# A change to a kernel

A Trainium2 kernel in raw Bass. Each change is traced through the code before it is run; then its result is given, and at the end why.

## The inputs

From the reference program:

~~~python
D_MODEL = 1024
BATCH = 1
SEQ = 256
DEPTH = 2
CTX_LEN = 256
GRID_W = 64
EPS = 1e-6
SSM_WIDTH = 512
SSM_GROUP = 16
SSM_GROUPS = SSM_WIDTH // SSM_GROUP
SSM_STATE = 64
DT_MIN = 0.001
DT_MAX = 0.1
RET_WIDTH = 512
RET_HEADS = 4
RET_HEAD_DIM = RET_WIDTH // RET_HEADS
RET_CHUNK = 128
ROPE_BASE = 10000.0
PEER_HEADS = 8
PEER_NKEYS = 128
PEER_EXPERTS = PEER_NKEYS * PEER_NKEYS
PEER_DKEY = 128
PEER_TOPK = 16
PEER_BLOCK = 128
IN_COLS = SSM_WIDTH + 4 * RET_WIDTH + 2 * D_MODEL
IN_SPLITS = (SSM_WIDTH, SSM_WIDTH + RET_WIDTH, SSM_WIDTH + 2 * RET_WIDTH,
             SSM_WIDTH + 3 * RET_WIDTH, SSM_WIDTH + 4 * RET_WIDTH,
             SSM_WIDTH + 4 * RET_WIDTH + D_MODEL)
kernel_name = "hybrid_s5_retention_peer_diffusion_trunk"
~~~

The reference program's inputs, by name, type and shape:

~~~text
x: float32 [1, 256, 1024]
c: float32 [1, 1024]
ctx: float32 [1, 256, 1024]
c_ctx: float32 [1024]
w_mod: float32 [2, 1024, 6144]
b_mod: float32 [2, 6144]
norm1_g: float32 [2, 1024]
norm2_g: float32 [2, 1024]
w_in: float32 [2, 1024, 4608]
ssm_B_re: float32 [2, 32, 64, 16]
ssm_B_im: float32 [2, 32, 64, 16]
ssm_C_re: float32 [2, 32, 16, 64]
ssm_C_im: float32 [2, 32, 16, 64]
ssm_D: float32 [2, 512]
ssm_lam_re_f: float32 [2, 32, 64]
ssm_lam_im_f: float32 [2, 32, 64]
ssm_log_dt_f: float32 [2, 32]
ssm_lam_re_b: float32 [2, 32, 64]
ssm_lam_im_b: float32 [2, 32, 64]
ssm_log_dt_b: float32 [2, 32]
w_ssm_glu: float32 [2, 512, 2048]
ret_decay_f: float32 [2, 4]
ret_decay_b: float32 [2, 4]
w_ret_up: float32 [2, 512, 1024]
w_out: float32 [2, 1024, 1024]
peer_w_q: float32 [2, 1024, 1024]
peer_sub_keys: float32 [2, 8, 2, 128, 64]
peer_u: float32 [2, 16384, 1024]
peer_v: float32 [2, 16384, 1024]
final_norm_g: float32 [1024]
~~~

## The kernel

This version passes the check below. Parts that the changes do not touch are left out, as marked.

~~~python
import math
from contextlib import ExitStack
import concourse.bass as bass
import numpy as np
from concourse import mybir
P = 128
DM = 1024
KD = DM // P
CTX, SEQ = 256, 256
TL = CTX + SEQ
DEPTH = 2
SSM = 512
NT = 16
CT = SSM // P
RH = 4
GRID_W = 64
EPS = 1e-6
NH, NK, TOPK = 8, 128, 16
# ... lines 19 to 24 left out
FRONT_UNITS = 6
# ... lines 26 to 29 left out
F32R = mybir.dt.float32r
BF16 = mybir.dt.bfloat16
I32 = mybir.dt.int32
U32 = mybir.dt.uint32
# ... lines 34 to 40 stand in the diff
C_N = 757
NG, T8 = 32, 8
NC = TL // T8
M_T, M_COS, M_SIN, M_N = 0, NC, NC + SEQ, NC + 2 * SEQ
# ... lines 45 to 56 left out
for _l in range(DEPTH):
    STAGES += [("norm1", _l, 0), ("front", _l, 0), ("s5", _l, 0), ("ret", _l, 0), ("merge", _l, 0)]
# ... lines 59 to 82 left out
def units_of(stage):
    return {"mod": EARLY, "front": FRONT_UNITS + LATE * (stage[1] == 0), "s5": 4 * S5_ITER, "ret": DIST_UNIT,
# ... lines 85 to 91 left out
BASE = first_units()
# ... lines 93 to 117 left out
class Chain:
    def __init__(self, eng, sem):
        self.eng, self.sem, self.n, self.extra = eng, sem, 0, None
    def value(self):
        return self.n if self.extra is None else self.extra + self.n
    def link(self, ins):
        self.mark(ins)
        self.eng.wait_ge(self.sem, self.value())
    def mark(self, ins):
        ins.then_inc(self.sem, 1)
        self.n += 1
# ... lines 129 to 133 left out
def build_program(nc, a, until=None):
    stages = STAGES if until is None else STAGES[:until]
    ctx = ExitStack()
    with ctx:
        def sb(name, shape, dt=F32, on=ctx):
            return on.enter_context(nc.sbuf_tensor(name, shape, dt))
        def sem(name):
            return ctx.enter_context(nc.semaphore(name))
# ... lines 142 to 151 left out
        cst = sb("cst", [P, C_N])
        par = sb("par", [P, N_N])
        s5p = sb("s5p", [P, 6, LANES])
        lg = sb("lg", [P, DEPTH * 2 * RH])
# ... lines 156 to 164 left out
        mcol = sb("mcol", [P, 48], on=mix)
# ... lines 166 to 177 left out
        kT = sb("kT", [P, RH, TL], on=mix)
# ... lines 179 to 190 left out
        qT, gT, gsT, grT = pj[:, 0:4, :], pj[:, 4:8, :], pj[:, 8:16, :], pj[:, 16:24, :]
        sub = ExitStack()
# ... lines 193 to 196 left out
        sub = ExitStack()
# ... lines 198 to 201 left out
        sub = ExitStack()
# ... lines 203 to 229 left out
        sub = ExitStack()
        decay = sb("decay", [P, RH, 2, 512], on=sub)
        dtmp = sb("dtmp", [P, RH, 512], on=sub)
# ... lines 233 to 238 stand in the diff
        mL = sb("mL", [P, KD, TL], F32R, on=sub)
        sub.close()
        sub = ExitStack()
# ... lines 242 to 315 left out
        ps = ctx.enter_context(nc.psum_tensor("ps", [P, 8, 512], F32))
# ... lines 317 to 325 left out
        dve_own, act_own = sem("dve_own"), sem("act_own")
        cond_zero, cond_ready, mod_row, mod_col, mod_done = sem("cond_zero"), sem("cond_ready"), sem("mod_row"), sem("mod_col"), sem("mod_done")
        mod_out = sem("mod_out")
# ... lines 329 to 333 left out
        u2_ps, u2_copied, s_ps, s_taken, hx_ready = (
            sem("u2_ps"), sem("u2_copied"), sem("s_ps"), sem("s_taken"), sem("hx_ready"))
# ... lines 336 to 338 left out
        proj_out = sem("proj_out")
        phase_ready, table_ready = sem("phase_ready"), sem("table_ready")
        nth_ready = sem("nth_ready")
# ... lines 342 to 349 stand in the diff
        qr_ready, score_out, score_ready = sem("qr_ready"), sem("score_out"), sem("score_ready")
        exp_in, exp_out, pick_ready, pick_ps, pick_col = (
            sem("exp_in"), sem("exp_out"), sem("pick_ready"), sem("pick_ps"), sem("pick_col"))
# ... lines 353 to 369 left out
        ident = cst[:, C_ID:C_ID + P]
        hL = pj[:, 0:KD, 0:CTX]
        iota = cst[:, C_IOTA:C_IOTA + P]
        eps = cst[:, C_EPS:C_EPS + 1]
# ... lines 374 to 383 left out
        def slot(u, k, n):
            return ring[:, u % RING, 0:k * n].rearrange("p (k n) -> p k n", n=n)
# ... lines 386 to 409 left out
        def _(sp):
            sp.dma_start(cst[:, :], a["consts"]).then_inc(const_in, 16)
            sp.dma_start(par[:, :], a["params"]).then_inc(const_in, 16)
            sp.dma_start(xT[:, :, :], a["x_t"]).then_inc(const_in, 16)
            def load(u, src, i=None, per=0):
# ... lines 415 to 421 left out
                sp.dma_start(ring[:, u % RING, 0:w], src).then_inc(unit_in[u % RING], 16)
# ... lines 423 to 430 left out
            def load_in(l, k, i=None):
                e, n = BASE[("experts", l, 0)] + k, units_before(("experts", l, 0)) + k - RING
                if i is not None:
                    sp.wait_ge(a_ready, i * RING + (n + 1))
                    src = a["experts"][l, bass.ds(i * RING + k, 1)].rearrange("o p n -> (o p) n")
                else:
# ... lines 437 to 440 left out
                    src = a["experts"][l, k]
                sp.dma_start(ring[:, e % RING, 0:DM], src[:, 0:DM]).then_inc(u_in[e % RING], 16)
            def load_out(l, k, i=None):
                e = BASE[("experts", l, 0)] + k
                sp.wait_ge(used[e % RING], e // RING if i is None else i + e // RING)
                src = a["experts"][l, k] if i is None else a["experts"][l, bass.ds(i * RING + k, 1)].rearrange("o p n -> (o p) n")
                sp.dma_start(ring[:, e % RING, DM:2 * DM], src[:, DM:2 * DM]).then_inc(unit_in[e % RING], 16)
# ... lines 448 to 462 left out
            for st in stages:
# ... lines 464 to 475 left out
                elif kind == "s5":
                    def taps(i):
# ... lines 478 to 482 left out
                        for b in range(T8):
                            src = scratch.rearrange("(j r) g x -> r g j x", j=4)[0:16, :, :, 16 * b:16 * b + P]
                            dst = mk[16 * b:16 * b + 16, :, :].rearrange("p (g j) x -> p g j x", g=2)
                            sp.dma_start(dst, src).then_inc(m_in, 16)
# ... lines 487 to 503 left out
                elif kind == "route":
# ... lines 505 to 508 left out
                    half = next_mod(st)
# ... lines 510 to 543 left out
        def _(pool):
# ... lines 545 to 548 left out
            for st in stages:
# ... lines 550 to 592 left out
                elif kind == "ret" and l == 0:
                    pool.wait_ge(proj_out, 18)
                    pool.dma_start(xT[:, :, :], a["x_t"]).then_inc(x_again, 16)
        @block.tensor
        def _(pe):
            pe.wait_ge(const_in, 48)
            def mm(out, w, x, start, stop, **k):
                return pe.matmul(out, w, x, start=start, stop=stop, **k)
# ... lines 601 to 625 left out
            for st in stages:
# ... lines 627 to 640 left out
                elif kind == "front":
                    for k in range(FRONT_UNITS):
                        f = u + front_at(l, k)
                        arrived(pe, f)
                        if k >= 2:
                            pe.wait_ge(proj_out, 18 * l + k - 1)
                        b = 2 * (k % 2)
                        high, low = front_high_at(k), elo[:, f % RING, :]
                        pe.wait_ge(fwh_ready, FRONT_UNITS * l + k + 1)
                        if k < 4:
# ... lines 651 to 656 left out
                            if k == 0:
                                for part in range(3):
                                    if part == 1:
                                        pe.wait_ge(fwl_ready, FRONT_UNITS * l + 1)
# ... lines 661 to 667 left out
                            else:
                                pe.wait_ge(fwl_ready, FRONT_UNITS * l + k + 1)
# ... lines 670 to 673 left out
                        else:
                            pe.wait_ge(fwl_ready, FRONT_UNITS * l + k + 1)
# ... lines 676 to 682 left out
                        if l == 0:
                            if k == 1:
                                pe.wait_ge(proj_out, 1)
# ... lines 686 to 689 left out
                elif kind == "s5":
                    lo, hi = layer_width(l)
                    w_ = hi - lo
                    pe.wait_ge(proj_out, 18 * l + FRONT_UNITS)
                    def chunks(i):
                        n = 4 * l + i
                        pe.wait_ge(ys_ready, max(n - 1, 0))
# ... lines 697 to 702 left out
                    def weights(i, c):
                        n = 4 * l + i
                        pe.wait_ge(q_ready, n + 1)
                        if c == 0:
                            pe.wait_ge(s_taken, n)
# ... lines 708 to 735 left out
                    def read(i):
# ... lines 737 to 739 left out
                        for g in range(4):
                            for k in range(3):
                                for h_ in range(2):
                                    q = 4 * h_ + g
                                    w_, x_ = (u2[:, 0, q, :], mk[:, q, :]) if k == 0 else (hx[:, k - 1, q, :], gk[:, k - 1, q, 0:P])
                                    last = mm(ps[HALF * h_:HALF * h_ + HALF, 6, g * P:g * P + P], w_, x_, k == 0, k == 2)
                        last.then_inc(yn_ps, 1)
                    def columns(i):
# ... lines 748 to 751 left out
                        else:
                            pe.wait_ge(ys_ready, n)
                        for t in range(T8):
                            for h_ in range(2):
                                last = mm(ps[HALF * h_:HALF * h_ + HALF, 7, NC * t:NC * t + NC], ynat[:, t, :],
                                          ident[:, NC * h_:NC * h_ + NC], True, True)
                        last.then_inc(yt_ps, 1)
                    def side(k, i):
                        v = u + 4 * i + 1 + k
                        arrived(pe, v)
                        pe.wait_ge(proj_out, 18 * l + FRONT_UNITS + 3 * i + max(k - 1, 0))
                        b = 2 * (k % 2)
                        w = slot(v, 2 * KD, P)
# ... lines 765 to 768 left out
                        for j in range(2):
                            for c in range(KD):
                                if l:
                                    last = mm(ps[:, b + j, 0:w_], w[:, j * KD + c, :], hL[:, c, :],
                                              c == 0, c == KD - 1)
                                else:
                                    high, low = side_high_at(3 * i + k), elo[:, v % RING, :]
                                    s_ = slice((j * KD + c) * P, (j * KD + c + 1) * P)
                                    mm(ps[:, b + j, :], high[:, s_], hHi[:, c, :], c == 0, False)
# ... lines 778 to 783 stand in the diff
                    pe.wait_ge(mod_out, 1)
                    taps(0)
                    weights(0, 1)
                    for i in range(S5_ITER):
                        ahead = i + 1 < S5_ITER
# ... lines 789 to 793 left out
                        if ahead:
                            chunks(i + 1)
                        if not l:
                            side(1, i)
                        if ahead:
                            arrived(pe, u + 4 * (i + 1))
# ... lines 800 to 805 stand in the diff
                        if ahead:
                            weights(i + 1, 1)
                        side(2, i)
                        if ahead and not l:
# ... lines 810 to 825 stand in the diff
                        ob = ps[:, 6 + hd % 2, :]
                        for t in range(4):
                            last = mm(ob[:, CTX:TL], vN[:, t, hd * P:(hd + 1) * P], sd[:, hd % 2, t, :], t == 0, t == 3)
                        if lo == 0:
                            for t in range(2):
                                last = mm(ob[:, 0:CTX], vN[:, t, hd * P:(hd + 1) * P], sd[:, hd % 2, 4 + t, :],
# ... lines 832 to 838 stand in the diff
                            last = mm(ps[:, b + t // 2, (t % 2) * 256:(t % 2) * 256 + 256], kT[:, hd, t * P:(t + 1) * P],
                                      qT[:, hd, CTX:TL], True, True)
                        if lo == 0:
                            for t in range(2):
                                last = mm(ps[:, b + 2, t * 256:t * 256 + 256], kT[:, hd, t * P:(t + 1) * P],
                                          qT[:, hd, 0:CTX], True, True)
# ... lines 845 to 863 stand in the diff
                    def products(j, parts):
                        high, low = weights_of(j)
                        for part in parts:
                            xL = gL if part == 2 else uL
                            for c in range(CT):
                                s_ = slice((4 * part + c) * P, (4 * part + c + 1) * P)
                                o, xh, xl = ps[:, 2 * part + j % 2, 0:w_], ugH[:, CT * (part // 2) + c, lo:hi], xL[:, c, lo:hi]
                                if j == 0 and part == 2 and c % 2 == 0:
                                    pe.wait_ge(gl_ready, 2 * l + c // 2 + 1)
                                mm(o, high[:, s_], xh, c == 0, False)
                                mm(o, low[:, s_], xh, False, False)
                                last = mm(o, high[:, s_], xl, False, c == CT - 1)
# ... lines 876 to 883 stand in the diff
                        pe.wait_ge(m_ready, KD * l + j - 1)
                        products(j, (0, 1, 2))
                    for j in range(OUT_UNITS):
# ... lines 887 to 890 left out
                        for t in range(2):
                            o = ps[:, out_bank(j) + t, 0:w_]
                            for c in range(KD):
                                s_ = slice((t * KD + c) * P, (t * KD + c + 1) * P)
                                if j + t == 0:
                                    pe.wait_ge(ml_ready, KD * l + c + 1)
                                mm(o, high[:, s_], mH[:, c, 0:w_], c == 0, False)
                                mm(o, low[:, s_], mH[:, c, 0:w_], False, False)
                                last = mm(o, high[:, s_], mL[:, c, 0:w_], False, c == KD - 1)
                        last.then_inc(used[v % RING], 1)
                elif kind == "route":
                    p = passes_before(st)
                    def queries(k, u=u, p=p, h=h):
# ... lines 904 to 906 left out
                        w = slot(u + k, 2 * KD, P)
                        for j in range(2):
                            for c in range(KD):
                                if k + j == 0:
                                    pe.wait_ge(h_ready, KD * norms_before(("norm2", l, h)) + c + 1)
                                last = mm(ps[:, k % 2, j * 256:j * 256 + 256], w[:, j * KD + c, :], h2T[:, c, :],
                                          c == 0, c == KD - 1)
                        last.then_inc(used[(u + k) % RING], 1)
                    def scores(k, p=p):
# ... lines 916 to 918 left out
                        for tb in range(2):
                            for j in range(2):
                                last = mm(ps[:, 2 + 2 * (k % 2) + tb, j * 256:j * 256 + 256],
# ... lines 922 to 934 left out
                    half = next_mod(st)
                    if half is not None:
                        pe.wait_ge(cond_ready, 2 + half)
# ... lines 938 to 972 left out
                elif kind == "experts":
# ... lines 974 to 986 left out
                    def up(k, i):
                        v = u + k
                        pe.wait_ge(ulo_ready, i * RING + (ub + k + 1))
                        hi, lo_ = ehi[:, k % 2, :], elo[:, v % RING, 0:DM]
# ... lines 991 to 997 left out
                    def down(k, i, end=False):
# ... lines 999 to 1001 left out
                        hi, lo_ = ehi[:, 2 + k % 2, :], elo[:, v % RING, DM:2 * DM]
# ... lines 1003 to 1046 left out
        def _(act):
            own = Chain(act, act_own)
# ... lines 1049 to 1056 left out
            def stddev(st, rs, w):
                n = norms_before(st)
                act.wait_ge(mean_ready, n + 1)
                act.activation(rs[:, 0:w], ps[:, mean_bank(st), 0:w], ACT.Sqrt, bias=eps).then_inc(std_ready, 1)
            def shifted(st, dst, w, lo, row):
                n = norms_before(st)
                for k in range(KD):
                    act.wait_ge(h_scaled, KD * n + k + 1)
                    for hf in range(w // 256):
# ... lines 1066 to 1068 left out
                        src = d if row else scaled(st[1], k, s)
# ... lines 1070 to 1096 left out
            for st in stages:
                kind, l, h = st
                u = BASE[st]
                if kind == "mod":
# ... lines 1101 to 1105 left out
                    act.activation(sp_(S_DT), par[:, N_LAM + 128:N_LAM + 192], ACT.Exp).then_inc(s5_lam, 1)
# ... lines 1107 to 1109 left out
                    act.activation(sp_(S_COS), sp_(S_T2), ACT.Sin, scale=-1.0,
                                   bias=cst[:, C_HPI:C_HPI + 1]).then_inc(s5_trig, 1)
# ... lines 1112 to 1129 left out
                elif kind == "front":
# ... lines 1131 to 1136 left out
                    act.activation(r8[:, :], s5p[:, S_LR, l * NG:(l + 1) * NG], ACT.Exp, scale=8.0).then_inc(pow_trig, 1)
                    for k in range(FRONT_UNITS):
                        unit_used(act, u + front_at(l, k))
                        b = 2 * (k % 2)
                        if k < 4:
                            src = ps[:, b:b + 2, :].rearrange("p b (t c) -> p (b t) c", c=256)
                            if k < 2:
                                dst = unat[:, 16 * k:16 * k + 16, :, :].rearrange("p g r c -> p r g c")
                                src = src.rearrange("p r (g c) -> p r g c", c=16)
                            else:
                                dst = vN[:, :, (k - 2) * 256:(k - 1) * 256]
                        else:
                            dst, src = kT[:, 2 * k - 8:2 * k - 6, :], ps[:, b:b + 2, :]
                        if k == 0:
                            act.activation(dst[:, 0:2, :, :], ps[:, 0:2, 0:256].rearrange("p r (g c) -> p r g c", c=16), ACT.Copy)
                            act.activation(dst[:, 2:4, :, :], ps[:, 6:8, 0:256].rearrange("p r (g c) -> p r g c", c=16), ACT.Copy
                                           ).then_inc(proj_out, 1)
                        else:
                            act.activation(dst, src, ACT.Copy).then_inc(proj_out, 1)
# ... lines 1156 to 1162 left out
                    if l == 0:
                        act.wait_ge(mod_col, 2)
                        act.activation(mcol[:, :], ps[:, 6, 2 * 2 * KD:2 * 5 * KD], ACT.Copy).then_inc(mod_out, 1)
                elif kind == "s5":
                    lo, hi = layer_width(l)
                    w_ = hi - lo
                    def tables(i):
# ... lines 1170 to 1173 left out
                        own.link(act.activation(cos, phase[:, :, 0:16], ACT.Abs))
                        act.activation(cos, cos, ACT.Sin, scale=-TWO_PI_IN,
                                       bias=cst[:, C_HPI:C_HPI + 1])
                        act.activation(tab[:, 1, :, :].rearrange("p g (a b) -> p (g a) b", b=16), phase[:, :, 0:16], ACT.Sin, scale=TWO_PI_IN
# ... lines 1178 to 1183 left out
                    def taps_out(i):
# ... lines 1185 to 1187 left out
                        src = ps[:, 6, :].rearrange("p (g x) -> p g x", g=2)[:, :, 0:240]
                        act.activation(kbar[:, :, :], src, ACT.Copy).then_inc(k_copied, 1)
# ... lines 1190 to 1202 left out
                    def columns_out(i):
                        n = 4 * l + i
                        act.wait_ge(yt_ps, n + 1)
                        act.activation(uT[:, i, :].rearrange("p (c t) -> p c t", t=T8),
                                       ps[:, 7, :].rearrange("p (t c) -> p c t", t=T8), ACT.Copy).then_inc(ys_ready, 1)
                    def side_out(k, i):
                        unit_used(act, u + 4 * i + 1 + k)
                        b = 2 * (k % 2)
                        act.activation(pj[:, 6 * i + 2 * k:6 * i + 2 * k + 2, lo:hi], ps[:, b:b + 2, 0:w_],
                                       ACT.Copy).then_inc(proj_out, 1)
                        n = 3 * i + k + 2
                        if not l and n < 12:
# ... lines 1215 to 1220 stand in the diff
                    weights_out(0, 0)
                    taps_out(0)
                    weights_out(0, 1)
# ... lines 1224 to 1227 left out
                    for i in range(S5_ITER):
                        ahead = i + 1 < S5_ITER
# ... lines 1230 to 1233 left out
                        if ahead:
# ... lines 1235 to 1238 left out
                        if ahead and not l:
                            weights_out(i + 1, 0)
                        columns_out(i)
                        if ahead and l:
                            weights_out(i + 1, 0)
# ... lines 1244 to 1262 stand in the diff
                        merge_high(l, n)
                    act.wait_ge(proj_out, 18 * (l + 1))
                    act.activation(gT[:, :, lo:hi], gT[:, :, lo:hi], ACT.Silu).then_inc(gates_on, 1)
                    def copied(hd):
                        act.wait_ge(o_ps, l * RH + hd + 1)
                        act.activation(oT[:, hd, lo:hi], ps[:, 6 + hd % 2, lo:hi], ACT.Copy).then_inc(o_copied, 1)
                    def squared(half):
                        act.wait_ge(o_copied, RH * l + 2 * half + 2)
                        s_ = slice(2 * half, 2 * half + 2)
                        act.activation(osq[:, s_, lo:hi], oT[:, s_, lo:hi], ACT.Square).then_inc(osq_ready, 1)
# ... lines 1273 to 1279 stand in the diff
                    copied(2)
                    deviation(0)
                    copied(3)
                    squared(1)
                    deviation(1)
                    def out_high(half):
                        act.wait_ge(yr_ready, 2 * l + half + 1)
# ... lines 1287 to 1294 stand in the diff
                    def m_high(j):
                        act.wait_ge(m_ready, KD * l + j + 1)
                        act.activation(mH[:, j, 0:w_], mT[:, j, 0:w_], ACT.Copy).then_inc(mh_ready, 1)
                    act.wait_ge(yr_ready, 2 * (l + 1))
# ... lines 1299 to 1309 left out
                elif kind == "route":
# ... lines 1311 to 1316 left out
                    if l == DEPTH - 1:
                        act.wait_ge(h_ready, KD * (norms_before(("norm2", l, h)) + 1))
                        act.activation(h2d[:, :, :].rearrange("p c (s t) -> p c s t", s=2),
                                       h2T[:, :, 192:256].unsqueeze(2).to_broadcast([P, KD, 2, 64]), ACT.Copy
# ... lines 1321 to 1332 left out
                    half = next_mod(st)
                    if half is not None:
                        filled(cond1, 2 + half)
# ... lines 1336 to 1342 left out
                    act.activation(best[:, :, :, :], best[:, :, :, :], ACT.Exp).then_inc(exp_out, 1)
# ... lines 1344 to 1361 left out
                elif kind == "gates":
                    gb, ng = groups_before(st), dense_tokens(l) // 4
                    _, idxT, gate, _, _, _ = peer_tiles(l)
                    def columns(n):
                        count(act, gate_ps, gb + n + 2)
                        b, m = 4 + n % 4, n // 2
                        src = ps[:, b:b + 2, :].rearrange("p b (t n) -> p n b t", n=NK)
                        if l:
                            dst = gate[:, :, 4 * n:4 * n + 8].rearrange("p n (b t) -> p n b t", b=2)
                            act.activation(dst, src, ACT.Copy).then_inc(gate_ready, 2)
# ... lines 1372 to 1390 left out
                elif kind == "experts":
# ... lines 1392 to 1407 left out
                    def gathered(n, i):
# ... lines 1409 to 1411 left out
                        act.activation(gw[:, at], ga[:, at], ACT.Copy, scale=gval[:, from_]).then_inc(gw_ready, 1)
# ... lines 1413 to 1437 left out
        def _(dve):
            own = Chain(dve, dve_own)
# ... lines 1440 to 1458 left out
            def mod_tables(l, s0, s1, src, n_done):
                dve.wait_ge(mod_col, n_done)
                b = par[:, N_BMOD + 48 * l + KD * s0:N_BMOD + 48 * l + KD * s1].unsqueeze(2).to_broadcast([P, KD * (s1 - s0), 2])
                last = v.tensor_tensor(modT[:, l, s0:s1, :, :].rearrange("p s k c -> p (s k) c"),
                                       src.rearrange("p (a c) -> p a c", c=2), b, ALU.add)
                for n in range(2):
                    if s0 <= 3 * n + 1 < s1:
                        link(last)
                        g = par[:, N_G + 16 * l + 8 * n:N_G + 16 * l + 8 * n + 8].unsqueeze(2).to_broadcast([P, 8, 2])
                        link(v.tensor_scalar(gain[:, l, n, :, :], modT[:, l, 3 * n + 1, :, :], 1.0, None, ALU.add))
                        last = v.tensor_tensor(gain[:, l, n, :, :], gain[:, l, n, :, :], g, ALU.mult)
                last.then_inc(mod_done, 1)
                dve.wait_ge(mod_done, n_done)
            def front_low(l, k):
                r = (BASE[("front", l, 0)] + front_at(l, k)) % RING
                dve.wait_ge(fwh_ready, FRONT_UNITS * l + k + 1)
# ... lines 1475 to 1483 left out
            for st in stages:
# ... lines 1485 to 1574 left out
                elif kind == "s5":
                    lo, hi = layer_width(l)
# ... lines 1577 to 1640 left out
                    def states(i):
# ... lines 1642 to 1655 left out
                        v.tensor_tensor(x[1][:, :, 1:NC], sr, sin, ALU.mult).then_inc(s_taken, 1)
                        dve.wait_ge(s_taken, n + 1)
# ... lines 1658 to 1679 left out
                    for i in range(S5_ITER):
                        ahead, early = i + 1 < S5_ITER, l > 0 and i > 0
                        if ahead and early:
# ... lines 1683 to 1688 left out
                        if ahead:
# ... lines 1690 to 1695 left out
                        if ahead:
                            skip(i + 1)
                elif kind == "ret":
                    lo, hi = layer_width(l)
                    dist = slot(u, 4, 512)
                    arrived(dve, u)
                    dve.wait_ge(ys_ready, 4 * (l + 1))
                    for hd in range(RH):
                        b = (2 * l + 1) * RH + hd
                        last = v.tensor_scalar(dtmp[:, hd, :], dist[:, 1, :], lg[:, b:b + 1], None, ALU.mult)
                    link(last)
                    for hd in range(RH):
                        f = 2 * l * RH + hd
                        last = v.scalar_tensor_tensor(decay[:, hd, 0, :], dist[:, 0, :], lg[:, f:f + 1], dtmp[:, hd, :],
                                                      ALU.mult, ALU.add)
                    last.then_inc(decay_arg, 1)
                    for j, src in enumerate((qT, kT)):
# ... lines 1713 to 1719 stand in the diff
                        dve.wait_ge(roped, 2 * l + j + 1)
                    dve.wait_ge(decay_ready, l + 1)
# ... lines 1722 to 1728 stand in the diff
                        if hd >= 2:
                            dve.wait_ge(o_ps, l * RH + hd - 1)
                        for g, (bank, which) in enumerate(((0, 1), (1, 0), (2, 0))[:3 if lo == 0 else 2]):
                            last = v.scalar_tensor_tensor(
                                sd[:, hd % 2, 2 * g:2 * g + 2, :].rearrange("p a t -> p (a t)"), ps[:, b + bank, :],
                                scale, decay[:, hd, which, :], ALU.mult, ALU.mult)
                        last.then_inc(sd_ready, 1)
                        if hd == 1:
                            dve.wait_ge(uh_ready, l + 1)
                            v.tensor_tensor(uL[:, :, lo:hi], uT[:, :, lo:hi], ugH[:, 0:CT, lo:hi].bitcast(F32), ALU.subtract
# ... lines 1739 to 1760 stand in the diff
                    def m_low(j):
                        dve.wait_ge(mh_ready, KD * l + j + 1)
                        v.tensor_tensor(mL[:, j, 0:w_], mT[:, j, 0:w_], mH[:, j, 0:w_].bitcast(F32), ALU.subtract).then_inc(ml_ready, 1)
                    dve.wait_ge(gates_on, 2 * l + 2)
                    for j in range(MERGE_UNITS):
                        dve.wait_ge(sg_ready, KD * l + j + 1)
                        unit_used(dve, u + j)
                        own.mark(v.tensor_tensor(mt1[:, j % 2, 0:w_], ps[:, j % 2, 0:w_], sgb[:, j % 2, 0:w_], ALU.mult))
                        link(v.tensor_tensor(mt2[:, j % 2, 0:w_], ps[:, 4 + j % 2, 0:w_], grT[:, j, lo:hi], ALU.mult))
                        link(v.tensor_tensor(mt1[:, j % 2, 0:w_], mt1[:, j % 2, 0:w_], gsT[:, j, lo:hi], ALU.mult))
# ... lines 1771 to 1777 left out
                    for j in range(OUT_UNITS):
# ... lines 1779 to 1781 left out
                        for t in range(2):
                            for side in range(lo // CTX, 2):
                                k = 2 * j + t
                                xs = xT[:, k, CTX * side:CTX * side + 256]
                                last = v.scalar_tensor_tensor(
                                    xs, ps[:, out_bank(j) + t, CTX * side - lo:CTX * side - lo + 256],
                                    modT[:, l, 2, k, side:side + 1], xs, ALU.mult, ALU.add)
                        last.then_inc(x_ready, 1)
                elif kind == "route":
# ... lines 1791 to 1794 left out
                    for hd in range(NH + 1):
# ... lines 1796 to 1815 left out
                        if key:
                            one, two = top[:, :, 2 * hd, :], top[:, :, 2 * hd + 1, :]
                            for r0, r1, cols, at in CAND_ROWS:
                                n_, shape = (r1 - r0) * cols, [P, 2, r1 - r0, cols]
# ... lines 1820 to 1888 left out
                    half = next_mod(st)
# ... lines 1890 to 1909 left out
                elif kind == "experts":
# ... lines 1911 to 1934 left out
                    def step(k, i, ahead, first=0):
# ... lines 1936 to 1958 left out
                        parts = ((slice(128, 192), slice(0, 64)), (slice(0, 128), slice(64, 192))) if l else (
                            (slice(0, 384), slice(0, 384)),)
# ... lines 1961 to 1963 left out
                        if ahead:
                            u_low(k + 2, i)
                    def turns(first, n):
                        with dve.Fori(0, n) as i:
                            own.loop(i, 2 * RING)
                            for k in range(RING):
                                step(k, i, True, first)
                            own.end(n)
# ... lines 1972 to 1984 left out
                    for k in range(KD):
# ... lines 1986 to 1990 left out
                        for side in range(l, 2):
                            xs = xT[:, k, CTX * side:CTX * side + 256]
                            y_ = ps[:, 4 + k // 2, (k % 2) * 256:(k % 2) * 256 + 256] if l else ps[:, k, CTX * side:CTX * side + 256]
                            last = v.scalar_tensor_tensor(xs, y_, modT[:, l, 5, k, side:side + 1], xs, ALU.mult, ALU.add)
                        last.then_inc(x_ready, 1)
def constants():
# ... lines 1997 to 2003 stand in the diff
            c[k + 32, C_PERM + k] = -1.0
        else:
            c[k - 32, C_PERM + k] = 1.0
# ... lines 2007 to 2009 left out
    for lanes, drive, out in ((slice(0, HALF), k, k + 1), (slice(HALF, P), 7 - k, 8 - k)):
# ... lines 2011 to 2015 left out
    c[:, C_EPS] = EPS
# ... lines 2017 to 2019 left out
    c[:, C_HPI] = np.float32(1.5707962)
# ... lines 2021 to 2100 left out
~~~

## The check

Each version is built for the chip and then run in the instruction-level simulator with its race detector on. The run must end, and the outputs must be finite and agree with the reference within bounds. A version can fail by a data race, a semaphore race, a deadlock, NaN or inf, wrong values, a read of memory that it has not written, or a refusal by the build. The simulator fills memory that was never written with NaN and refuses most reads of bytes that still belong to an earlier tile. The race detector takes semaphore waits and drains, with what follows from them, as order. Queue order serves between TensorE's matmuls and transposes, except in the row-tile case below; on another engine it does not order a compute instruction's write after an earlier compute instruction's read, whatever the distance. It also counts as data races, when nothing orders them, two engines on one PSUM bank and 32-partition quadrant, reads included; two matmuls from different row tiles of one tiling mode into one bank and quadrant; and two Pool instructions in which different Q7 cores both read or both write the same 16 partitions, the cores being counted from each operand's start partition. A wait on an engine's compute instruction covers its earlier compute instructions. Most reads of SBUF or PSUM bytes last written under another tensor's name are refused, padding included.

## Change 1, to the kernel above

~~~diff
--- before.py
+++ after.py
@@ -34,7 +34,7 @@
 ALU = mybir.AluOpType
 ACT = mybir.ActivationFunctionType
 AX_X = mybir.AxisListType.X
-C_ID, C_ONES_D, C_ONES_H, C_IOTA, C_PERM, C_I16, C_EPS, C_HPI = 0, 128, 256, 384, 512, 640, 656, 657
+C_ID, C_ONES_D, C_STRIP, C_IOTA, C_PERM, C_I16, C_EPS, C_HPI = 0, 128, 256, 384, 512, 640, 656, 657
 C_SEL = 658
 C_POW, C_DIAG = 660, 677
 C_PAIR = 693
@@ -233,6 +233,7 @@
         sd = sb("sd", [P, 2, 6, 256], on=sub)
         oT = sb("oT", [P, RH, TL], on=sub)
         osq = sb("osq", [P, RH, TL], on=sub)
+        orow = sb("orow", [8, 2, P], on=sub)
         mwH = sb("mwH", [P, 2, SLOT], F32R, on=sub)
         sub.close()
         sub = ExitStack()
@@ -342,8 +343,8 @@
         rope_ps, roped = sem("rope_ps"), sem("roped")
         decay_arg, decay_ready = sem("decay_arg"), sem("decay_ready")
         score_ps, sd_ready, o_ps, o_copied = sem("score_ps"), sem("sd_ready"), sem("o_ps"), sem("o_copied")
-        osq_ready, omean_ready, ostd_ready, yr_ready, ys_ready = (
-            sem("osq_ready"), sem("omean_ready"), sem("ostd_ready"), sem("yr_ready"), sem("ys_ready"))
+        osq_ready, omean_ready, ostd_ready, orstd_ready, obc_ready, yr_ready, ys_ready = (
+            sem("osq_ready"), sem("omean_ready"), sem("ostd_ready"), sem("orstd_ready"), sem("obc_ready"), sem("yr_ready"), sem("ys_ready"))
         uh_ready, ul_ready, gh_ready, gl_ready = sem("uh_ready"), sem("ul_ready"), sem("gh_ready"), sem("gl_ready")
         mwh_ready, mwl_ready, mh_ready, ml_ready = sem("mwh_ready"), sem("mwl_ready"), sem("mh_ready"), sem("ml_ready")
         gates_on, sg_ready, m_ready, x_ready = sem("gates_on"), sem("sg_ready"), sem("m_ready"), sem("x_ready")
@@ -778,6 +779,16 @@
                                     mm(ps[:, b + j, :], low[:, s_], hHi[:, c, :], False, False)
                                     last = mm(ps[:, b + j, :], high[:, s_], hLo0[:, c, :], False, c == KD - 1)
                         last.then_inc(used[v % RING], 1)
+                    def rotated():
+                        pe.wait_ge(s_taken, 4 * (l + 1))
+                        pe.wait_ge(proj_out, 18 * l + FRONT_UNITS + 2)
+                        for j, src in enumerate((qT, kT)):
+                            if j:
+                                pe.wait_ge(ys_ready, 4 * (l + 1))
+                            for hd in range(RH):
+                                last = mm(ps[:, 4 + 2 * j + hd // 2, (hd % 2) * 256:(hd % 2) * 256 + 256],
+                                          cst[:, C_PERM:C_PERM + P], src[:, hd, CTX:TL], True, True)
+                            last.then_inc(rope_ps, 1)
                     chunks(0)
                     arrived(pe, u)
                     weights(0, 0)
@@ -800,6 +811,8 @@
                         if ahead and not l:
                             weights(i + 1, 0)
                         columns(i)
+                        if not ahead:
+                            rotated()
                         if ahead and l:
                             weights(i + 1, 0)
                             taps(i + 1)
@@ -810,16 +823,10 @@
                             taps(i + 1)
                 elif kind == "ret":
                     lo = layer_width(l)[0]
-                    pe.wait_ge(proj_out, 18 * (l + 1))
-                    for j, src in enumerate((qT, kT)):
-                        for hd in range(RH):
-                            last = mm(ps[:, 2 * j + hd // 2, (hd % 2) * 256:(hd % 2) * 256 + 256],
-                                      cst[:, C_PERM:C_PERM + P], src[:, hd, CTX:TL], True, True)
-                        last.then_inc(rope_ps, 1)
+                    pe.wait_ge(proj_out, 18 * (l + 1) - 1)
                     pe.wait_ge(roped, 2 * (l + 1))
                     pe.wait_ge(ys_ready, 4 * (l + 1))
                     def outs(hd):
-                        b = 3 * (hd % 2)
                         pe.wait_ge(sd_ready, l * RH + hd + 1)
                         if hd >= 2:
                             pe.wait_ge(o_copied, l * RH + hd - 1)
@@ -832,7 +839,9 @@
                                           t == 0, t == 1)
                         last.then_inc(o_ps, 1)
                     for hd in range(RH):
-                        b = 3 * (hd % 2)
+                        b = 3 * ((hd + 1) % 2)
+                        if hd == 1:
+                            pe.wait_ge(proj_out, 18 * (l + 1))
                         if hd >= 2:
                             pe.wait_ge(sd_ready, l * RH + hd - 1)
                         for t in range(4):
@@ -845,19 +854,28 @@
                         last.then_inc(score_ps, 1)
                         if hd >= 1:
                             outs(hd - 1)
+                    blocks = (TL - lo) // P
                     def means(half):
                         pe.wait_ge(osq_ready, 2 * l + half + 1)
-                        for hd in (2 * half, 2 * half + 1):
-                            last = mm(ps[:, hd, lo:TL], cst[:, C_ONES_H:C_ONES_H + P], osq[:, hd, lo:TL], True, True)
+                        for j in range(2 * blocks):
+                            hd, t = 2 * half + j // blocks, lo + (j % blocks) * P
+                            last = mm(ps[0:8, 3 + 3 * half, 0:P], cst[:, C_STRIP + 7 - j:C_STRIP + 15 - j], osq[:, hd, t:t + P],
+                                      j == 0, j == 2 * blocks - 1)
                         last.then_inc(omean_ready, 1)
+                    def spread(half):
+                        pe.wait_ge(orstd_ready, 2 * l + half + 1)
+                        for j in range(2 * blocks):
+                            t = lo + (j % blocks) * P
+                            last = mm(ps[:, 4 + 2 * half + j // blocks, t:t + P], ident[0:2 * blocks, j:j + 1].to_broadcast([2 * blocks, P]),
+                                      orow[0:2 * blocks, half, :], True, True)
+                        last.then_inc(obc_ready, 1)
                     means(0)
                     outs(RH - 1)
-                    means(1)
+                    spread(0)
                 elif kind == "merge":
                     lo, hi = layer_width(l)
                     w_ = hi - lo
                     pe.wait_ge(ys_ready, 4 * (l + 1))
-                    pe.wait_ge(ostd_ready, 2 * (l + 1))
                     def weights_of(n):
                         pe.wait_ge(mwl_ready, (MERGE_UNITS + OUT_UNITS) * l + n + 1)
                         return mwH[:, n % 2, :], elo[:, (u + n) % RING, :]
@@ -876,8 +894,11 @@
                         if 2 in parts:
                             last.then_inc(used[(u + j) % RING], 1)
                     pe.wait_ge(ul_ready, l + 1)
-                    for j in range(2):
-                        products(j, (0, 1))
+                    products(0, (0,))
+                    means(1)
+                    products(0, (1,))
+                    spread(1)
+                    products(1, (0, 1))
                     for j in range(2):
                         products(j, (2,))
                     for j in range(2, MERGE_UNITS):
@@ -1215,6 +1236,15 @@
                             if n == 10:
                                 act.wait_ge(u2_ps, 4)
                             side_high(n)
+                    def decays():
+                        dist = slot(BASE[("ret", l, 0)], 4, 512)
+                        act.wait_ge(decay_arg, l + 1)
+                        act.activation(decay[:, :, 0, :], decay[:, :, 0, :], ACT.Exp)
+                        for hd in range(RH):
+                            f, b = 2 * l * RH + hd, (2 * l + 1) * RH + hd
+                            act.activation(decay[:, hd, 1, :], dist[:, 2, :], ACT.Exp, scale=lg[:, f:f + 1])
+                            last = act.activation(dtmp[:, hd, :], dist[:, 3, :], ACT.Exp, scale=lg[:, b:b + 1])
+                        last.then_inc(decay_ready, 1)
                     if l:
                         act.wait_ge(h_rebuilt, 1)
                     chunks_out(0)
@@ -1244,19 +1274,13 @@
                             taps_out(i + 1)
                         if ahead:
                             weights_out(i + 1, 1)
+                        else:
+                            decays()
                         side_out(2, i)
                         if ahead and not l:
                             taps_out(i + 1)
                 elif kind == "ret":
                     lo, hi = layer_width(l)
-                    dist = slot(u, 4, 512)
-                    act.wait_ge(decay_arg, l + 1)
-                    act.activation(decay[:, :, 0, :], decay[:, :, 0, :], ACT.Exp)
-                    for hd in range(RH):
-                        f, b = 2 * l * RH + hd, (2 * l + 1) * RH + hd
-                        act.activation(decay[:, hd, 1, :], dist[:, 2, :], ACT.Exp, scale=lg[:, f:f + 1])
-                        last = act.activation(dtmp[:, hd, :], dist[:, 3, :], ACT.Exp, scale=lg[:, b:b + 1])
-                    last.then_inc(decay_ready, 1)
                     act.wait_ge(ys_ready, 4 * (l + 1))
                     act.activation(ugH[:, 0:CT, lo:hi], uT[:, :, lo:hi], ACT.Copy).then_inc(uh_ready, 1)
                     for n in range(2):
@@ -1273,7 +1297,8 @@
                     def deviation(half):
                         act.wait_ge(omean_ready, 2 * l + half + 1)
                         s_ = slice(2 * half, 2 * half + 2)
-                        act.activation(osq[:, s_, lo:hi], ps[:, s_, lo:hi], ACT.Sqrt, bias=eps).then_inc(ostd_ready, 1)
+                        n_ = 2 * (hi - lo) // P
+                        act.activation(orow[0:n_, half, :], ps[0:n_, 3 + 3 * half, 0:P], ACT.Sqrt, bias=eps[0:n_, :]).then_inc(ostd_ready, 1)
                     copied(0)
                     copied(1)
                     squared(0)
@@ -1287,8 +1312,8 @@
                         s_ = slice(2 * half, 2 * half + 2)
                         act.activation(ugH[:, CT + 2 * half:CT + 2 * half + 2, lo:hi], gT[:, s_, lo:hi], ACT.Copy).then_inc(gh_ready, 1)
                     out_high(0)
+                    out_high(1)
                     act.activation(pj[:, 8:24, lo:hi], pj[:, 8:24, lo:hi], ACT.Sigmoid).then_inc(gates_on, 1)
-                    out_high(1)
                 elif kind == "merge":
                     lo, hi = layer_width(l)
                     w_ = hi - lo
@@ -1713,7 +1738,7 @@
                         dve.wait_ge(rope_ps, 2 * l + j + 1)
                         cos = mcst[:, M_COS:M_COS + 256].unsqueeze(1).to_broadcast([P, RH, 256])
                         sin = mcst[:, M_SIN:M_SIN + 256].unsqueeze(1).to_broadcast([P, RH, 256])
-                        pp = ps[:, 2 * j:2 * j + 2, :].rearrange("p b (a t) -> p (b a) t", a=2)
+                        pp = ps[:, 4 + 2 * j:6 + 2 * j, :].rearrange("p b (a t) -> p (b a) t", a=2)
                         own.mark(v.tensor_tensor(oT[:, :, 0:256], pp, sin, ALU.mult))
                         link(v.tensor_tensor(src[:, :, CTX:TL], src[:, :, CTX:TL], cos, ALU.mult))
                         v.tensor_tensor(src[:, :, CTX:TL], src[:, :, CTX:TL], oT[:, :, 0:256], ALU.add).then_inc(roped, 1)
@@ -1722,7 +1747,7 @@
                     v.tensor_tensor(decay[:, :, 1, :], decay[:, :, 1, :], dtmp[:, :, :], ALU.add).then_inc(used[u % RING], 1)
                     scale = P ** -0.5
                     for hd in range(RH):
-                        b = 3 * (hd % 2)
+                        b = 3 * ((hd + 1) % 2)
                         dve.wait_ge(score_ps, l * RH + hd + 1)
                         if hd == 0:
                             unit_used(dve, u)
@@ -1739,22 +1764,37 @@
                                             ).then_inc(ul_ready, 1)
                         if hd >= 2:
                             merge_low(l, hd - 2)
-                    for half in range(2):
+                    n_ = 2 * (hi - lo) // P
+                    def gated(half):
                         s_ = slice(2 * half, 2 * half + 2)
+                        dve.wait_ge(gates_on, 2 * l + 1)
+                        dve.wait_ge(o_copied, RH * l + 2 * half + 2)
+                        own.mark(v.tensor_tensor(gT[:, s_, lo:hi], oT[:, s_, lo:hi], gT[:, s_, lo:hi], ALU.mult))
+                    def inverse(half):
                         dve.wait_ge(ostd_ready, 2 * l + half + 1)
-                        dve.wait_ge(o_copied, RH * l + 2 * half + 2)
-                        link(v.reciprocal(osq[:, s_, lo:hi], osq[:, s_, lo:hi]))
-                        link(v.tensor_tensor(oT[:, s_, lo:hi], oT[:, s_, lo:hi], osq[:, s_, lo:hi], ALU.mult))
-                        dve.wait_ge(gates_on, 2 * l + 1)
-                        v.tensor_tensor(gT[:, s_, lo:hi], oT[:, s_, lo:hi], gT[:, s_, lo:hi], ALU.mult).then_inc(yr_ready, 1)
-                    if l == 0:
-                        dve.wait_ge(mod_out, 1)
-                        mod_tables(0, 2, 5, mcol[:, :], 2)
-                    for half in range(2):
+                        v.reciprocal(orow[0:n_, half, :], orow[0:n_, half, :]).then_inc(orstd_ready, 1)
+                    def normal(half):
+                        s_ = slice(2 * half, 2 * half + 2)
+                        dve.wait_ge(obc_ready, 2 * l + half + 1)
+                        dve.wait_ge(dve_own, own.value())
+                        v.tensor_tensor(gT[:, s_, lo:hi], gT[:, s_, lo:hi], ps[:, 4 + 2 * half:6 + 2 * half, lo:hi], ALU.mult
+                                        ).then_inc(yr_ready, 1)
+                    def out_low(half):
                         s_ = slice(2 * half, 2 * half + 2)
                         dve.wait_ge(gh_ready, 2 * l + half + 1)
                         v.tensor_tensor(gL[:, s_, lo:hi], gT[:, s_, lo:hi], ugH[:, CT + 2 * half:CT + 2 * half + 2, lo:hi].bitcast(F32),
                                         ALU.subtract).then_inc(gl_ready, 1)
+                    gated(0)
+                    inverse(0)
+                    normal(0)
+                    gated(1)
+                    inverse(1)
+                    out_low(0)
+                    normal(1)
+                    out_low(1)
+                    if l == 0:
+                        dve.wait_ge(mod_out, 1)
+                        mod_tables(0, 2, 5, mcol[:, :], 2)
                 elif kind == "merge":
                     lo, hi = layer_width(l)
                     w_ = hi - lo
@@ -1997,7 +2037,7 @@
     c = np.zeros((P, C_N), np.float32)
     c[:, C_ID:C_ID + P] = np.eye(P)
     c[:, C_ONES_D:C_ONES_D + P] = 1.0 / DM
-    c[:, C_ONES_H:C_ONES_H + P] = 1.0 / P
+    c[:, C_STRIP + 7] = 1.0 / P
     c[:, C_IOTA:C_IOTA + P] = np.arange(P)
     for k in range(P):
         if k % 64 < 32:
~~~

### Trace

1. Hunks, in order.
- `C_ONES_H` becomes `C_STRIP` (column 256).
- New `orow` [8, 2, 128] fp32, 1 KiB per partition, placed before `mwH`.
- New semaphores `orstd_ready`, `obc_ready`.
- PE `rotated()`: banks 4..7, waits `s_taken`, `proj_out`, `ys_ready`; called after `columns(3)`.
- PE ret: rotation removed, `proj_out` wait 18(l+1)-1, score base `b` flipped, extra wait at hd 1.
- PE `means` writes `ps[0:8, 3 or 6]`; new `spread` writes banks 4..7.
- PE merge: `ostd_ready` wait removed; `means(1)`, `spread(1)` interleaved.
- ACT `decays()` moved before `side_out(2, 3)`; `deviation` writes `orow`; Sigmoid after `out_high(1)`.
- DVE: rope reads banks 4..7, `b` flipped, tail split into four functions, `mod_tables` last.
- Constants: only column `C_STRIP + 7` holds 1/128.

2. Are the inputs of `rotated` written? `front` brings `proj_out` to 18l+6, which includes `kT`. `side_out(0,0)` writes `pj[:, 0:2]` (18l+7), `side_out(1,0)` writes `pj[:, 2:4]` (18l+8). `qT` is `pj[:, 0:4]`, and the wait is `FRONT_UNITS + 2` = 8. Only ACT increments `proj_out`, so the count is unambiguous.

3. Are its banks free? Bank 7 is read by `columns_out(3)`, the increment that makes `ys_ready` 4(l+1); j=1 waits for that, and the wait covers earlier ACT reads of bank 6 such as `taps_out`. For banks 4 and 5 the guard is `s_taken` 4(l+1), the fourth `states`. The s5 readers of banks 4 and 5 are left out. DVE reads 4,5 after `rope_ps` 2l+1 and 6,7 after 2l+2; meanwhile `side(2,3)` writes banks 0,1 and `side_out(1,3)` reads 2,3, all disjoint.

4. What went with the removed wait `proj_out` 18(l+1)? DVE's rope writes are no longer behind `side(2,3)`. They touch `src[:, :, CTX:TL]`; for l=1 `side` reads `hL = pj[:, 0:KD, 0:CTX]`, other columns. They also write `oT[:, :, 0:256]`, which shares space with s5 buffers; `dve.wait_ge(ys_ready, 4 * (l + 1))` covers the s5 chain up to `columns_out(3)`. The placement of `side_high_at`, `hHi` and `hLo0` is left out.

5. Does the early `decays()` close a cycle? ACT waits `decay_arg` l+1. DVE gives it after `arrived(dve, u)` and `ys_ready` 4(l+1); `columns_out(3)` stands before `decays()` on ACT. PE `side(2,3)` waits `proj_out` 18l+6+9+1 = 18l+16, met before `side_out(1,3)` makes it 18l+17. No printed wait on this path needs `side_out(2,3)`; the waits of `load` are left out. For memory: the ACT write of `dtmp` follows DVE's reads through `decay_arg`, which also carries the arrival of `dist` and DVE's wait on `ys_ready`. `dist` uses `BASE[("ret", l, 0)]`, the same slot as DVE's `u`.

6. Score banks, l=0. hd 0: b=3, banks 3,4,5. Bank 3 was read by `side_out(1,3)` (`proj_out` 17, waited); banks 4,5 by rope (`roped` 2, waited). hd 1: b=0, banks 0,1,2; `side_out(2,3)` reads 0,1 and gives 18, waited at `hd == 1`. hd 2: b=3 after `sd_ready` 1. hd 3: b=0 after `sd_ready` 2. DVE uses the same formula for `b`. `outs` writes banks 6,7 after `roped` 2. For l=1 the values are 35, 36, `roped` 4, `sd_ready` 5 and 6.

7. `means`, values. l=0: blocks = 4, j = 0..7. The weight slice starts at column 263-j, so 263 falls at position j: j=0 gives 263:271, j=7 gives 256:264. Columns 256..270 are otherwise zero from `np.zeros`. Row j accumulates the mean over partitions for head `2*half + j//4`, token block `j%4`. `start` is set at j=0 only, one group in that bank and quadrant. l=1: blocks = 2, rows 0..3 filled, n_ = 4. `spread` with `ident[0:n, j]` broadcast to 128 columns yields `orow[j, half, :]` on every partition, at bank `4+2*half+j//blocks`, columns t:t+128, the same mapping. Each matmul has `start`; the Trainium skill, PSUM — Partial Sum Buffer, states that this clears bits, not data, so earlier blocks remain. The result is o·silu(g)/sqrt(mean+eps), as before up to rounding.

8. Banks of `means` and `spread`. `means(0)` writes bank 3 after `outs(2)` waited `sd_ready` 4l+3, DVE's reads of 3,4,5. `deviation(0)` reads it after `omean_ready`; DVE is then on banks 0..2. `spread(0)` writes 4,5 under the same `sd_ready` wait. `means(1)` writes bank 6 after `osq_ready` 2l+2, and `squared(1)` waited `o_copied` 4l+4, so `copied(2)` and `copied(3)` are complete. `spread(1)` overwrites 6,7 after `orstd_ready` 2l+2, behind `ostd_ready` 2l+2, the read of bank 6 by `deviation(1)`. All `spread` operands start at partition 0, one row tile.

9. Merge without the `ostd_ready` wait. `products(0,(0,))` bank 0, `(1,)` bank 2, then banks 1 and 3. Banks 0..2 were read by DVE for hd 3; `outs(3)` waited `sd_ready` 4l+4. Bank 3 was read by `deviation(0)`, ordered through `orstd_ready` 2l+1 in `spread(0)`. `products(j,(2,))` writes 4,5, read by `normal(0)`; `pe.wait_ge(gl_ready, 2 * l + c // 2 + 1)` at c=0 waits on `out_low(0)`, later on DVE, and covers it. Banks 6,7 in the output phase follow `m_ready`, after `normal(1)`.

10. `orow` and `gT`. ACT writes `orow[0:n_, half]`, DVE inverts after `ostd_ready`, PE reads rows `0:2*blocks` = n_ after `orstd_ready`; no unwritten row is read. `gated` waits `gates_on` 2l+1 and `o_copied`; `normal` waits `dve_own` for that write; `out_high` reads after `yr_ready`. `mL` (16 KiB) overlays `decay` (16 KiB), short of `osq` and `orow`.

11. Tail order, l=0. ACT `deviation(0)`, DVE `inverse(0)`, PE `spread(0)`, DVE `normal(0)`. PE `products(0,(0,))` needs `ul_ready` 1 (DVE hd 1) and `mwl_ready` 1 (`merge_low` at hd 2), both earlier. Then `means(1)`, `deviation(1)`, `inverse(1)`, `out_high(0)`, `out_low(0)`, `spread(1)`, `normal(1)`, `out_high(1)`, Sigmoid, `out_low(1)`. Each wait has its increment earlier in this sequence. `means` and `spread` stay bound in the PE function in merge, with the same `l` and `lo`.

12. Legality. `normal` has one PSUM input. `deviation` has input, output and bias on partitions 0..n_-1. Matmul outputs of `means` and `spread` are 128 fp32 columns in one bank. The stationary operand of `spread` has a free step of 0 in fp32; its partitions come from dim 0, and on a zero step for such an operand the Trainium skill does not say. The stack that holds `orow` grows by 1 KiB; the total cannot be formed.

13. Weighing. No printed line yields a fault. Open points, by likelihood: the early `oT` write against unprinted side buffers (race), a refusal of the broadcast stationary operand or of the extra 1 KiB, unprinted readers of banks 4,5. The riskiest new printed access is `spread(1)` overwriting bank 6, closed by `pe.wait_ge(orstd_ready, 2 * l + half + 1)`. The version is expected to pass.

Verdict before the run: it passes the check (chance of passing: 72 in 100).

### Result

The version passed the check. It also gave the right result on a Trainium2 chip.

## Why change 1 passed

A near version read memory that it had not written, or went out of bounds:

~~~text
RuntimeError: Attempt to read data for sbuf tensor orow (id: 62) accessed memory that's potentially conflicting with
  - u2 (line 139, 
~~~

From that version to this one:

~~~diff
--- before.py
+++ after.py
@@ -867,6 +867,6 @@
                         for j in range(2 * blocks):
                             t = lo + (j % blocks) * P
-                            last = mm(ps[:, 4 + 2 * half + j // blocks, t:t + P], ident[0:8, j:j + 1].to_broadcast([8, P]),
-                                      orow[:, half, :], True, True)
+                            last = mm(ps[:, 4 + 2 * half + j // blocks, t:t + P], ident[0:2 * blocks, j:j + 1].to_broadcast([2 * blocks, P]),
+                                      orow[0:2 * blocks, half, :], True, True)
                         last.then_inc(obc_ready, 1)
                     means(0)
~~~

The narrowest point is the row count of `orow` in layer 1, where `lo` is 256 and `blocks` is 2. `deviation` writes `orow[0:n_, half, :]` with `n_ = 2 * (hi - lo) // P`, which is 8 for l=0 and 4 for l=1, and `inverse` touches the same rows. `spread` contracts over `ident[0:2 * blocks, j:j + 1]` and `orow[0:2 * blocks, half, :]`; `2 * blocks` equals `n_` in both layers, so each row read was just written under the name `orow`, ordered by `pe.wait_ge(orstd_ready, 2 * l + half + 1)`.

The near version read `orow[:, half, :]`, all 8 rows. That is exact for l=0, but in l=1 rows 4 to 7 are not rewritten. `orow` lies in a `sub` stack whose bytes other stages reuse, and the message names `u2` as the conflicting tensor; likely the s5 stage of layer 1 wrote those bytes after layer 0 had filled them. The deciding rule comes from the check: most reads of bytes last written under another tensor's name are refused, this matmul's read among them. The zero weights that `ident[0:8, j:j + 1]` gives rows 4 to 7 for j below 4 do not remove the read. The near version's effect on a chip: not run.

The trace in hindsight. Step 10 decided it: PE reads rows `0:2*blocks`, equal to `n_` (8, then 4), so "no unwritten row is read". Left-out lines carried steps 3, 4 and 5 (s5 readers of banks 4 and 5, placement of the side buffers, waits of `load`), `layer_width` in step 7, `out_bank` in step 9 and the `mwl_ready` increments in step 11. The result settles the open points of step 13: the build accepted the zero-step stationary operand and the extra 1 KiB, the chip run was right, and the detector reported no race on `oT` or on banks 4 and 5.

To carry over. When a new small buffer is filled to a row count that depends on the layer and lies in reused SBUF space, compare the rows each reader spans with the rows written in that same layer. A matmul reads its whole contraction range, zero-weighted rows included.
